# A change to a kernel

A Trainium2 kernel in raw Bass. Each change is traced through the code before it is run; then its result is given, and at the end why.

## The inputs

From the reference program:

~~~python
D_MODEL = 1024
BATCH = 1
SEQ = 256
DEPTH = 2
HGRN_HEADS = 4
HGRN_DIM = 128
HGRN_WIDTH = HGRN_HEADS * HGRN_DIM
RET_HEADS = 4
RET_DIM = 128
RET_WIDTH = RET_HEADS * RET_DIM
SWA_Q_HEADS = 8
SWA_KV_HEADS = 2
SWA_DIM = 64
SWA_Q_WIDTH = SWA_Q_HEADS * SWA_DIM
SWA_KV_WIDTH = SWA_KV_HEADS * SWA_DIM
WINDOW = 128
SWA_BLOCK = 128
N_BRANCHES = 3
CHUNK = 64
ROPE_THETA = 10000.0
N_MEM = 256
X_HEADS = 4
X_DIM = D_MODEL // X_HEADS
PEER_HEADS = 8
PEER_N_KEYS = 128
PEER_N_EXPERTS = PEER_N_KEYS * PEER_N_KEYS
PEER_TOPK = 16
PEER_QDIM = 256
PEER_HALF = PEER_QDIM // 2
PEER_TOK_BLOCK = 128
EPS = 1e-6
NEG_BIG = -1e30
TINY = 1e-30
IN_SIZES = (HGRN_WIDTH,) * 4 + (RET_WIDTH,) * 4 + (SWA_Q_WIDTH, SWA_KV_WIDTH, SWA_KV_WIDTH, N_BRANCHES * D_MODEL)
IN_COLS = int(sum(IN_SIZES))
IN_SPLITS = tuple(int(c) for c in np.cumsum(IN_SIZES)[:-1])
kernel_name = 'hybrid_hgrn2_retnet_swa_peer'
_drawn_inputs = setup_inputs
def setup_inputs(seed: int = 0) -> dict:
    key = jax.random.key(seed)
    ks = jax.random.split(key, 24)
    f32 = jnp.float32
    nrm = lambda k, shape, scale: jax.random.normal(k, shape, f32) * scale
    gain = lambda k, shape: 1.0 + 0.02 * jax.random.normal(k, shape, f32)
    offset = jax.random.randint(ks[2], (BATCH, 1), 0, 4096, dtype=jnp.int32)
    positions = offset + jnp.arange(SEQ, dtype=jnp.int32)[None, :]
    return {
        'x': nrm(ks[0], (BATCH, SEQ, D_MODEL), 1.0),
        'mem': nrm(ks[1], (BATCH, N_MEM, D_MODEL), 1.0),
        'positions': positions,
        'ln_mix': gain(ks[3], (DEPTH, D_MODEL)),
        'w_in': nrm(ks[4], (DEPTH, D_MODEL, IN_COLS), D_MODEL ** -0.5),
        'lb_param': nrm(ks[5], (DEPTH, HGRN_WIDTH), 1.0),
        'hgrn_norm': gain(ks[6], (DEPTH, HGRN_WIDTH)),
        'swa_sinks': nrm(ks[7], (DEPTH, SWA_Q_HEADS), 0.5),
        'w_br_hgrn': nrm(ks[8], (DEPTH, HGRN_WIDTH, D_MODEL), HGRN_WIDTH ** -0.5),
        'w_br_ret': nrm(ks[9], (DEPTH, RET_WIDTH, D_MODEL), RET_WIDTH ** -0.5),
        'w_br_swa': nrm(ks[10], (DEPTH, SWA_Q_WIDTH, D_MODEL), SWA_Q_WIDTH ** -0.5),
        'w_out': nrm(ks[11], (DEPTH, D_MODEL, D_MODEL), D_MODEL ** -0.5),
        'ln_xq': gain(ks[12], (DEPTH, D_MODEL)),
        'ln_xkv': gain(ks[13], (DEPTH, D_MODEL)),
        'w_xq': nrm(ks[14], (DEPTH, D_MODEL, D_MODEL), D_MODEL ** -0.5),
        'w_xk': nrm(ks[15], (DEPTH, D_MODEL, D_MODEL), D_MODEL ** -0.5),
        'w_xv': nrm(ks[16], (DEPTH, D_MODEL, D_MODEL), D_MODEL ** -0.5),
        'w_xo': nrm(ks[17], (DEPTH, D_MODEL, D_MODEL), D_MODEL ** -0.5),
        'ln_ffn': gain(ks[18], (DEPTH, D_MODEL)),
        'peer_wq': nrm(ks[19], (DEPTH, D_MODEL, PEER_HEADS * PEER_QDIM), D_MODEL ** -0.5),
        'peer_keys': nrm(ks[20], (DEPTH, 2, PEER_HEADS, PEER_N_KEYS, PEER_HALF), PEER_HALF ** -0.5),
        'peer_u': nrm(ks[21], (DEPTH, PEER_N_EXPERTS, D_MODEL), D_MODEL ** -0.5),
        'peer_v': nrm(ks[22], (DEPTH, PEER_N_EXPERTS, D_MODEL), PEER_HEADS ** -0.5),
        'ln_final': gain(ks[23], (D_MODEL,)),
    }
def setup_inputs(seed=0):
    import zlib
    import numpy as np
    out = dict(_drawn_inputs(seed))
    spreads = {}
    factors = {'swa_sinks': 4.165, 'ln_xq': 3.651, 'ln_xkv': 3.042, 'ln_final': 2.904}
    for name, (base, spread) in spreads.items():
        noise = np.random.default_rng([zlib.crc32(name.encode()), seed]).standard_normal(out[name].shape)
        drawn = base * np.exp(spread * noise) if base else spread * noise
        out[name] = jnp.asarray(drawn.astype(out[name].dtype))
    for name, factor in factors.items():
        out[name] = (out[name] * factor).astype(out[name].dtype)
    return out
~~~

## The kernel

This version passes the check below. Parts that the changes do not touch are left out, as marked.

~~~python
from contextlib import ExitStack
import numpy as np
import concourse.bass as bass
from concourse import mybir
ALU = mybir.AluOpType
ACT = mybir.ActivationFunctionType
AX = mybir.AxisListType
F32 = mybir.dt.float32
F32R = mybir.dt.float32r
BF16 = mybir.dt.bfloat16
I32 = mybir.dt.int32
U32 = mybir.dt.uint32
P = 128
D = 1024
KC = D // P
T = 256
NT = T // P
# ... lines 18 to 21 left out
HEADS = 4
SWA_DIM = 64
N_MEM = 256
# ... lines 25 to 28 left out
SLOTS = 4
# ... lines 30 to 42 left out
G_RQ, G_RK, G_RV, G_RG, G_SQ, G_SKV, G_HF, G_HQ, G_HI, G_HG = range(10)
G_GATE = 10
G_BR0, G_LATE, G_BR1, G_BR2 = 15, 16, 17, 18
G_BR = (G_BR0, G_BR1, G_BR2)
G_OUT, G_XK, G_XQ, G_XV, G_XO = 19, 21, 23, 25, 27
G_WQ = 29
G_AHEAD = 33
G_MAIN = G_AHEAD + AHEAD // SLOTS
N_MAIN = (NK - AHEAD) // 2
# ... lines 52 to 62 stand in the diff
def lay_constants():
    f = np.float32
    lin = np.arange(64, dtype=f) * (f(1) / f(63))
    lin[-1] = 1
    ret = (10000.0 ** (-lin.astype(np.float64))).astype(f)
# ... lines 68 to 96 left out
def build(nc, a):
    ctx = ExitStack()
    with ctx:
# ... lines 100 to 102 left out
        def sem(name):
            if name not in sems:
                sems[name] = ctx.enter_context(nc.semaphore(name))
            return sems[name]
        x = sb("x", [P, KC, T])
        ring = sb("ring", [P, SLOTS, D])
        w_hi = sb("w_hi", [P, SLOTS, D], F32R)
        w_lo = sb("w_lo", [P, SLOTS, D], F32R)
        h_r = sb("h_r", [P, 2, KC, T], F32R)
        with nc.sbuf_tensor("o_r", [P, 6144], F32R) as o_r:
# ... lines 113 to 115 left out
        ident = sb("ident", [P, P])
# ... lines 117 to 139 left out
        def part(at, *shape, dt=F32, of=arena):
            n = int(np.prod(shape)) // (2 if dt is BF16 else 1)
            v = of[:, at:at + n]
            if of is arena and dt is not F32:
                v = v.bitcast(dt)
            if len(shape) == 1:
                return v
            names = "abcd"[:len(shape)]
            return v.rearrange(f"p ({' '.join(names)}) -> p {' '.join(names)}",
                               **{k: n for k, n in zip(names, shape)})
        rq = part(0, HEADS, T)
        rk = part(1024, HEADS, T)
        rtmp = part(2048, HEADS, T)
        st = part(3072, HEADS, 3 * P)
        rv = part(4608, NT, 512)
        rg = part(5632, HEADS, T)
        rgs = part(6656, HEADS, T)
        hf = part(7680, HEADS, T)
        hq = part(8704, HEADS, T)
# ... lines 159 to 167 stand in the diff
        cosb = part(23552, 2, T)
        sinb = part(24064, 2, T)
        ang = part(2304, T)
        red = part(2816, T)
        posi = part(2816, T, dt=I32)
        rot = part(24576, 2, P)
        rrms = rq
# ... lines 175 to 192 left out
        xv = part(18688, NT, D)
# ... lines 194 to 221 left out
        mn_r = [part(0, KC, N_MEM, of=o_r), part(2048, KC, N_MEM, of=o_r)]
# ... lines 223 to 226 left out
        hr = [h_r[:, 0], h_r[:, 1]]
        gated_r = [part(0, 2, T, of=o_r), part(512, 2, T, of=o_r)]
        bank = ctx.enter_context(nc.psum_tensor("banks", [P, 8, 512], F32))
# ... lines 230 to 245 left out
        def pview(b, banks, pattern, **k):
            return bank[:, b:b + banks, :].rearrange("p b n -> p (b n)").rearrange(pattern, **k)
        def tile_out(n):
            return bank[:, 4 + n % 2, 0:T]
# ... lines 250 to 258 left out
        def bc(ap, axis, n):
            s = list(ap.shape)
            s.insert(axis, n)
            return ap.unsqueeze(axis).to_broadcast(s)
        def loaded(eng, g, s):
            eng.wait_ge(sem(f"slot{s}_loaded"), (g + 1) * 16)
        def used(eng, g, s):
            eng.wait_ge(sem(f"slot{s}_used"), g + 2)
        block = ctx.enter_context(nc.Block())
        @block.sync
        def _(sp):
            sp.dma_start(lbp, a["lb"]).then_inc(sem("lb_loaded"), 16)
            sp.dma_start(smalls[:, :, :], a["small"]).then_inc(sem("small_loaded"), 16)
            def load(g, s):
                sp.dma_start(ring[:, s, :], a["stream"][bass.ds(g * SLOTS + s, 1)].rearrange("a p n -> (a p) n")
                             ).then_inc(sem(f"slot{s}_loaded"), 16)
# ... lines 275 to 278 left out
            for dst, src in ((freq[:, :], a["c_freq"]), (ident[:, :], a["c_ident"]), (iota_f[:, :], a["c_iota"])):
                sp.dma_start(dst, src).then_inc(sem("consts"), 16)
# ... lines 281 to 328 left out
            for n in range(2 * NT):
                sp.wait_ge(sem("final"), n + 1)
                cols = slice(n % 2 * 512, n % 2 * 512 + 512)
                sp.dma_start(a["out"][bass.ds(n // 2, 1), :, cols].rearrange("a p d -> (a p) d"), y_rows[:, n // 2, cols]
                             ).then_inc(sem("stored"), 16)
            sp.wait_ge(sem("stored"), 2 * NT * 16)
# ... lines 335 to 346 left out
        def _(pe):
# ... lines 348 to 350 left out
            pe.sem_inc(sem("spread"), 2)
            for s in range(SLOTS):
                pe.sem_inc(sem(f"slot{s}_used"), 1)
# ... lines 354 to 373 left out
            for l in range(DEPTH):
                def ev(name, n=1, per=1):
                    pe.wait_ge(sem(name), l * per + n)
                def settle():
                    pe.sem_inc(sem("pe_settled"), 1)
                def wait_tile(g, s):
                    pe.wait_ge(sem(f"low{s}"), l * GROUPS + g + 1)
                def bank_free(n):
                    pe.wait_ge(sem("bank_free"), l * TILES + n + 1)
                def all_free(n):
                    pe.wait_ge(sem("bank_free"), l * TILES + n + 2)
                def product3(out, lhs, rhs, first, last):
                    pe.matmul(out, lhs[0], rhs[0], start=first, stop=False)
                    pe.matmul(out, lhs[0], rhs[1], start=False, stop=False)
                    return pe.matmul(out, lhs[1], rhs[0], start=False, stop=last)
                def weights(s, k):
                    return [w[:, s, k * P:(k + 1) * P] for w in (w_hi, w_lo)]
                def feature_tile(g, s, n, src, norm=None, pairs=None, parts=None):
                    wait_tile(g, s)
                    bank_free(n)
                    for k in range(KC):
                        if norm is not None:
                            ev("p_ready", norm * SLOTS + k // 2 + 1, 3 * SLOTS)
                        if parts:
                            ev(parts, k + 1, KC)
                        if pairs and k % 2 == 0:
                            ev(pairs, k // 2 + 1, KC // 2)
                        m = product3(tile_out(s), weights(s, k), [v[:, k, :] for v in src], k == 0, k == KC - 1)
                    m.then_inc(sem(f"slot{s}_used"), 1)
                def wide_tile(g, s, n, src, pairs=None):
                    wait_tile(g, s)
                    bank_free(n)
                    for k in range(KC):
                        if pairs and k % 2 == 0:
                            ev(pairs, k // 2 + 1, KC // 2)
                        hi, lo = weights(s, k)
# ... lines 410 to 428 stand in the diff
                def groups(g0, count, n0, tile, src):
                    settle()
                    with pe.Fori(0, count) as i:
                        group(g0 + i, n0 + i * SLOTS, tile, src)
                settle()
                for t in range(2 * SLOTS):
                    feature_tile(G_RQ + t // SLOTS, t % SLOTS, T_RQ + t, u_r, parts=None if t else "u_ready")
# ... lines 436 to 440 left out
                for n, src in enumerate((rq, rk)):
                    for j in range(2):
                        all_free(T_RQ + (HEADS if n == 0 else HEADS + 2 * j + 2))
                        m = pe.matmul(bank[:, 2 * n + j, :], rot[:, 0, :], src[:, 2 * j:2 * j + 2, :],
                                      start=True, stop=True)
                    m.then_inc(sem("ret_rotated"), 1)
                token_group(G_RV, T_RV, hr)
                group(G_RG, T_RG, feature_tile, hr)
                ev("ret_roped")
                for hd in range(HEADS):
                    pe.matmul(bank[:, hd, 0:2 * P], rk[:, hd, 0:P], rq[:, hd, :], start=True, stop=True)
# ... lines 452 to 461 stand in the diff
                        v = values[:, :, hd * P:(hd + 1) * P]
                        pe.matmul(o[:, 0:P], v[:, 0, :], st[:, hd, 0:P], start=True, stop=True)
                        pe.matmul(o[:, P:T], v[:, 0, :], st[:, hd, P:2 * P], start=True, stop=False)
                        m = pe.matmul(o[:, P:T], v[:, 1, :], st[:, hd, 2 * P:3 * P], start=False, stop=True)
                    return m
                ev("ret_decayed")
                weighted(rv, 6).then_inc(sem("ret_summed"), 1)
                all_free(T_HF)
                for j in range(2):
# ... lines 471 to 476 stand in the diff
                for j in range(2):
                    m = pe.matmul(bank[:, j, :], ones[:, :], rtmp[:, 2 * j:2 * j + 2, :], start=True, stop=True)
                m.then_inc(sem("ret_normsum"), 1)
                group(G_HQ, T_HQ, feature_tile, hr)
                def window_scores(half):
                    p0 = half * SWA_DIM
                    for j in range(4):
                        q = wqk[p0:p0 + SWA_DIM, j, :]
                        k = wqk[p0:p0 + SWA_DIM, 4, :]
# ... lines 486 to 488 left out
                def window_turn(half):
                    ev("win_probs", half + 1, 2)
                    for j in range(4):
                        for n in range(3):
                            m = pe.transpose(bank[:, j, n * P:(n + 1) * P], wp[:, j, n * P:(n + 1) * P], ident[:, :])
                    m.then_inc(sem("win_turned"), 1)
                def window_values(half):
                    ev("win_turned_out", half + 1, 2)
                    p0 = half * SWA_DIM
                    o = pview(6, 2, "p (h t) -> p h t", h=4)
                    for j in range(4):
                        v = wv[:, :, p0:p0 + SWA_DIM]
                        pe.matmul(o[p0:p0 + SWA_DIM, j, 0:P], v[:, 0, :], wpt[:, j, 0:P], start=True, stop=True)
                        pe.matmul(o[p0:p0 + SWA_DIM, j, P:T], v[:, 0, :], wpt[:, j, P:2 * P], start=True, stop=False)
                        m = pe.matmul(o[p0:p0 + SWA_DIM, j, P:T], v[:, 1, :], wpt[:, j, 2 * P:3 * P],
# ... lines 504 to 509 stand in the diff
                if l == 0:
                    rms_sums(square, KC, sem("mem_squared"), 1, bank[:, 6, 0:T]).then_inc(sem("mem_summed"), 1)
                feature_tile(G_HG, 0, T_HG, hr)
                window_turn(0)
                for s in range(1, SLOTS):
                    feature_tile(G_HG, s, T_HG + s, hr)
# ... lines 516 to 519 left out
                group(G_GATE, T_GATE, feature_tile, hr)
                for s in (0, 1):
                    feature_tile(G_GATE + 1, s, T_GATE + 4 + s, hr)
                feature_tile(G_GATE + 1, 2, T_GATE + 6, hr)
                window_turn(1)
                feature_tile(G_GATE + 1, 3, T_GATE + 7, hr)
# ... lines 526 to 547 left out
                def branch_group(b):
                    all_free(T_BR[b])
                    ev("branch_low", (1, 3, 4)[b], 4)
                    for s in range(SLOTS):
# ... lines 552 to 557 left out
                        m.then_inc(sem(f"slot{s}_used"), 1)
# ... lines 559 to 561 left out
                weighted(hi, 6).then_inc(sem("hgrn_summed"), 1)
# ... lines 563 to 573 left out
                for s in range(SLOTS):
                    if s == 2:
                        folded_sum(l * 2)
                    wide_tile(G_XK, s, T_XK + s, wide_r)
                group(G_XK + 1, T_XK + 4, wide_tile, wide_r)
                ev("p_ready", 2 * SLOTS, 3 * SLOTS)
                groups(G_XQ, 2, T_XQ, wide_tile, h_r)
                xs = four.rearrange("p b (c m) -> p (b c) m", c=2)
                for hd in range(XH):
                    all_free(T_XQ + 2 * hd + 2)
                    for t in range(NT):
# ... lines 585 to 588 left out
                token_group(G_XV, T_XV, mn_r)
                ev("x_probs")
                xt = four.rearrange("p b (c t) -> p b c t", c=2)
                for hd in range(XH):
                    for t in range(NT):
                        for c in range(2):
# ... lines 595 to 603 stand in the diff
                    for c in range(2):
                        m = pe.matmul(xs[:, k, :], xv[:, c, k * P:(k + 1) * P], xpt[:, k // 2, c, :],
                                      start=(c == 0), stop=(c == 1))
                    if k % 2:
                        m.then_inc(sem("x_summed"), 1)
                with pe.Fori(0, 2) as i:
                    for s in range(SLOTS):
                        wide_tile(G_XO + i, s, T_XO + i * SLOTS + s, wide_r, pairs=None if s else "xo_low")
                def key_scores(i, r):
                    pe.wait_ge(sem("bank_free"), l * TILES + T_WQ + (i * 2 + r + 1) * SLOTS + 2)
                    pe.wait_ge(sem("keys_out"), l * 4 + i * 2 + r + 1)
                    for t in range(NT):
                        for k in range(SLOTS):
                            m = pe.matmul(bank[:, 2 * r + t, k * P:(k + 1) * P],
                                          pq[:, r * SLOTS + k, t * P:(t + 1) * P],
                                          keys[:, bass.ds((i * 2 + r) * SLOTS + k, 1), :].rearrange("p a n -> p (a n)"),
# ... lines 620 to 636 left out
                def up(g, s, b, parity):
# ... lines 638 to 641 left out
                    m.then_inc(sem(f"slot{s}_used"), 1)
                def up_wide(g, s, b, parity):
                    wait_tile(g, s)
                    pe.wait_ge(sem("up_free"), l * NK + b + 1)
                    for k in range(KC):
                        hi, lo = weights(s, k)
                        pe.matmul(wide_out(parity), hi, h_r[:, :, k, :], start=(k == 0), stop=False)
                        m = pe.matmul(tile_out(parity), lo, hr[0][:, k, :], start=False, stop=(k == KC - 1))
                    m.then_inc(sem(f"slot{s}_used"), 1)
# ... lines 651 to 690 left out
                def down(g, s, n, parity):
                    wait_tile(g, s)
                    pe.wait_ge(sem("gated"), l * NK + n + 1)
                    for t in range(NT):
# ... lines 695 to 699 left out
                        m.then_inc(sem(f"slot{s}_used") if t else sem("down_half"), 1)
# ... lines 701 to 720 left out
        def _(act):
            def high_part(g, s):
                loaded(act, g, s)
                act.activation(w_hi[:, s, :], ring[:, s, :], ACT.Copy).then_inc(sem(f"high{s}"), 1)
            act.sem_inc(sem("bank_free"), 2)
            act.sem_inc(sem("up_free"), 2)
            act.sem_inc(sem("keys_out"), 2)
            act.sem_inc(sem("keys_read"), 2)
            act.sem_inc(sem("spread_free"), 2)
            for parity in range(2):
                act.sem_inc(sem(f"gates_kept{parity}"), 16)
# ... lines 732 to 737 left out
            def unscaled_high(b, gain):
                for k in (2 * b, 2 * b + 1):
                    act.activation(u_r[0][:, k, :], x[:, k, :], ACT.Copy, scale=gain[:, k:k + 1]).then_inc(sem("u_high"), 1)
# ... lines 741 to 754 left out
            for l in range(DEPTH):
                def ev(name, n=1, per=1):
                    act.wait_ge(sem(name), l * per + n)
                def copied(n):
                    act.wait_ge(sem("bank_free"), l * TILES + n + 2)
                def split_next(g, s):
                    used(act, l * GROUPS + g, s)
                    high_part(l * GROUPS + g + 1, s)
                def parts(src, dst, made, at, per, done):
                    ev(made, at, per)
                    act.activation(dst, src, ACT.Copy).then_inc(sem(done), 1)
                def pair_high(n, b):
                    parts(pair_of(b), hr[0][:, 2 * b:2 * b + 2, :], "p_made", n * SLOTS + b + 1, 3 * SLOTS, "p_high")
                for dst, src in ((posi, a["pos"].partition_broadcast(P).rearrange("p a t -> p (a t)")), (rot, a["c_rot"])):
                    act.dma_start(dst, src).then_inc(sem("rope_tables"), 16)
                split_next(-1, 3)
                take_root(l * 3, 0)
                for t in range(2 * SLOTS):
# ... lines 773 to 775 left out
                    if t == SLOTS:
                        for dst, src in ((decay, a["c_decay"]), (level_mask, a["c_level"]), (window, a["c_window"])):
                            act.dma_start(dst, src).then_inc(sem("tables"), 16)
                        act.dma_start(mem, a["mem"]).then_inc(sem("mem_loaded"), 16)
                def evac(g, s, dst):
                    used(act, l * GROUPS + g, s)
                    act.activation(dst, tile_out(s).rearrange("p (a t) -> p a t", a=dst.shape[1]), ACT.Copy
                                   ).then_inc(sem("bank_free"), 1)
                    high_part(l * GROUPS + g + 1, s)
                def evac_low(g, s, dst):
                    used(act, l * GROUPS + g, s)
                    act.activation(dst, wide_out(s)[:, 1:2, :], ACT.Copy).then_inc(sem("low_out"), 1)
                    high_part(l * GROUPS + g + 1, s)
                def evac_group(g, out, n0=0):
                    for s in range(SLOTS):
                        evac(g, s, out(n0 + s))
                def evac_groups(g0, count, out):
                    with act.Fori(0, count) as i:
                        evac_group(g0 + i, out, i * SLOTS)
                def pass_group(g):
                    for s in range(SLOTS):
# ... lines 797 to 833 stand in the diff
                               scale=1.0 / P).then_inc(sem("ret_rooted"), 1)
                evac_group(G_HQ, by_feature(hq))
                def window_exp(half, heads=range(4)):
                    ev("win_max", half + 1, 2)
                    for j in heads:
                        for t, (c0, c1) in enumerate(((0, P), (P, 3 * P))):
# ... lines 840 to 844 left out
                def window_turned(half):
                    ev("win_turned", half + 1, 2)
                    act.activation(wpt, bank[:, 0:4, 0:3 * P], ACT.Copy).then_inc(sem("win_turned_out"), 1)
                def window_out(half):
                    ev("win_summed", half + 1, 2)
                    p0 = half * SWA_DIM
                    act.activation(branch_r[0][p0:p0 + SWA_DIM, 1, :, :],
                                   pview(6, 2, "p (h t) -> p h t", h=4)[p0:p0 + SWA_DIM], ACT.Copy
                                   ).then_inc(sem("branch_high"), 1)
                if l == 0:
# ... lines 855 to 867 stand in the diff
                                   ).then_inc(sem("hgrn_sig"), 1)
                if l == 0:
                    act.wait_ge(sem("mem_summed"), 1)
                    act.activation(minv[:, :], bank[:, 6, 0:T], ACT.Sqrt, bias=eps[:, :], scale=1.0 / D
                                   ).then_inc(sem("mem_rooted"), 1)
                window_turned(0)
                evac_group(G_HG, by_feature(hg))
# ... lines 875 to 909 left out
                act.activation(hgs, hg, ACT.Sigmoid).then_inc(sem("hgrn_sig"), 1)
# ... lines 911 to 932 left out
                def square_of(k, n):
                    act.wait_ge(sem("bank_free"), l * TILES + n + k + 3)
                    act.activation(square[:, k, :] if k else fold, x[:, k, :], ACT.Square).then_inc(sem("squared"), 1)
                for k in range(KC):
# ... lines 937 to 940 left out
                    square_of(k, T_OUT)
                evac_low(G_XK, 0, by_feature(kT)(0))
                evac_low(G_XK, 1, by_feature(kT)(1))
                take_root(l * 3 + 1)
                evac_low(G_XK, 2, by_feature(kT)(2))
                for b in range(SLOTS):
                    pair_high(1, b)
                    if b == 0:
                        evac_low(G_XK, 3, by_feature(kT)(3))
                    if b == 2:
                        evac_low(G_XK + 1, 0, by_feature(kT)(4))
                act.dma_start(keys, a["keys"][bass.ds(l, 1)].rearrange("a p g n -> (a p) g n")
                              ).then_inc(sem("keys_loaded"), 16)
                for s in range(1, SLOTS):
                    evac_low(G_XK + 1, s, by_feature(kT)(SLOTS + s))
                with act.Fori(0, 2) as i:
                    for s in range(SLOTS):
                        evac_low(G_XQ + i, s, by_feature(xq)(i * SLOTS + s))
                ev("x_max")
# ... lines 960 to 980 stand in the diff
                    for s in range(SLOTS):
                        split_next(G_XO + i, s)
                        k = i * SLOTS + s
                        act.wait_ge(sem("bank_free"), l * TILES + T_XO + k + 3)
                        act.activation(v_r[0][:, k, :], x[:, k, :], ACT.Copy, scale=small[:, gains["ffn"] + k:gains["ffn"] + k + 1]
                                       ).then_inc(sem("v_high"), 1)
                        square_of(k, T_XO)
                take_root(l * 3 + 2)
                for b in range(SLOTS):
                    split_next(G_WQ, b)
                    pair_high(2, b)
                def scores_out(i, r):
                    act.wait_ge(sem("keys_scored"), l * 4 + i * 2 + r + 1)
                    act.wait_ge(sem("keys_read"), l * 4 + i * 2 + r + 1)
                    act.activation(kscore[:, r], bank[:, 2 * r:2 * r + 2, :].rearrange("p t (k n) -> p t k n", k=SLOTS),
                                   ACT.Copy).then_inc(sem("keys_out"), 1)
                for i in range(2):
                    if i:
                        evac(G_WQ + 2, 0, by_feature(pq)(0))
# ... lines 1000 to 1007 left out
                def gelu(g, s, parity, slot):
                    used(act, l * GROUPS + g, s)
                    act.activation(actv[:, slot, :] if isinstance(slot, int) else
                                   actv[:, bass.ds(slot, 1), :].rearrange("p a t -> p (a t)"),
                                   tile_out(parity), ACT.Gelu).then_inc(sem("up_free"), 1)
# ... lines 1013 to 1057 left out
                def up_low(i, r):
                    used(act, l * GROUPS + G_MAIN + i, 2 * r)
                    act.activation(low_half[:, r, :], wide_out(r)[:, 1, :], ACT.Copy).then_inc(sem("up_low"), 1)
                    high_part(l * GROUPS + G_MAIN + i + 1, 2 * r)
                def gelu_whole(n, r):
                    act.wait_ge(sem("up_whole"), l * (NK - AHEAD) + n + 1)
                    act.activation(actv[:, TURN + n, :] if isinstance(n, int) else
                                   actv[:, bass.ds(TURN + n, 1), :].rearrange("p a t -> p (a t)"),
                                   tile_out(r), ACT.Gelu).then_inc(sem("up_free"), 1)
# ... lines 1067 to 1122 left out
        def _(dve):
            chained = [0]
            def link(ins):
                chained[0] += 1
                ins.then_inc(sem("setup_chain"), 1)
                dve.wait_ge(sem("setup_chain"), chained[0])
# ... lines 1129 to 1138 left out
            dve.sem_inc(sem("lb_shifted"), 1)
# ... lines 1140 to 1151 left out
            def low_whole(g, s):
                dve.wait_ge(sem(f"high{s}"), g + 1)
                dve.tensor_tensor(w_lo[:, s, :], ring[:, s, :], w_hi[:, s, :], ALU.subtract).then_inc(sem(f"low{s}"), 1)
# ... lines 1155 to 1165 left out
            def fold_pair(l, b):
# ... lines 1167 to 1170 left out
                dve.tensor_tensor(o, o, square[:, 2 * b:2 * b + 2, :], ALU.add).then_inc(sem("folded"), 1)
# ... lines 1172 to 1179 left out
            for l in range(DEPTH):
                def link(ins):
                    chained[0] += 1
                    ins.then_inc(sem("chain"), 1)
                    dve.wait_ge(sem("chain"), chained[0])
                def ev(name, n=1, per=1):
                    dve.wait_ge(sem(name), l * per + n)
                def settle():
                    dve.sem_inc(sem("settled"), 1)
                def out_of_banks(n):
                    dve.wait_ge(sem("bank_free"), l * TILES + n + 2)
                def low_of(dst, src, hi, high, at, per, done):
                    ev(high, at, per)
                    dve.tensor_tensor(dst, src, hi, ALU.subtract).then_inc(sem(done), 1)
# ... lines 1194 to 1202 left out
                def angle(n, dst, quarter):
# ... lines 1204 to 1210 left out
                    dve.tensor_scalar(dst[:, n, :], red_p, -pi, None, ALU.max).then_inc(sem("angles"), 1)
                    ev("angles", 2 * n + (1 if quarter == 0 else 2), 4)
                def scaled_evac(g, s, dst):
                    used(dve, l * GROUPS + g, s)
                    dve.tensor_tensor(dst, tile_out(s), rinv[:, :], ALU.mult).then_inc(sem("bank_free"), 1)
# ... lines 1216 to 1230 left out
                low_whole(l * GROUPS, 3)
# ... lines 1232 to 1243 left out
                link(dve.tensor_scalar(ang, posf, freq[:, 0:1], None, ALU.mult))
                first_evac(5)
                pair_low(0, 3)
                angle(0, sinb, 0.0)
# ... lines 1248 to 1266 stand in the diff
                out_of_banks(T_SQ)
                ev("tables", 48, 48)
# ... lines 1269 to 1275 stand in the diff
                dve.tensor_tensor(rrms, rrms, rgs, ALU.mult).then_inc(sem("ret_out"), 1)
                low_of(branch_r[1][:, 0, :, :], rrms, branch_r[0][:, 0, :, :], "branch_high", 1, 4, "branch_low")
                mx2 = mx[:, :].rearrange("p (j t) -> p j t", t=2)
                def window_low(half):
                    p0 = half * SWA_DIM
                    low_of(branch_r[1][p0:p0 + SWA_DIM, 1, :, :],
                           pview(6, 2, "p (h t) -> p h t", h=4)[p0:p0 + SWA_DIM],
                           branch_r[0][p0:p0 + SWA_DIM, 1, :, :], "branch_high", 2 + half, 4, "branch_low")
                def window_softmax(half, between=None):
                    ev("win_scored", half + 1, 2)
                    link(dve.scalar_tensor_tensor(wp, bank[:, 0:4, 0:3 * P], SWA_DIM ** -0.5, bc(window, 1, 4),
                                                  ALU.mult, ALU.add))
                    link(dve.tensor_reduce(mx2[:, :, 0], wp[:, :, 0:P], AX.X, ALU.max))
                    link(dve.tensor_reduce(mx2[:, :, 1], wp[:, :, P:3 * P], AX.X, ALU.max))
                    sk = bc(sink[:, half * 4:half * 4 + 4], 2, 2)
                    link(dve.tensor_tensor(mx2, mx2, sk, ALU.max))
                    link(dve.tensor_tensor(esink[:, :].rearrange("p (j t) -> p j t", t=2), sk, mx2, ALU.subtract))
# ... lines 1293 to 1314 left out
                dve.sem_inc(sem("level_ready"), 1)
# ... lines 1316 to 1357 left out
                dve.sem_inc(sem("hgrn_scores"), 1)
# ... lines 1359 to 1361 left out
                def gate_branch(b, tiles=range(SLOTS)):
                    g0 = GATES_OF[b]
                    ev("gates_ready", b + 1, 3)
                    for s in tiles:
# ... lines 1366 to 1369 left out
                        if b == 0:
                            dve.tensor_tensor(o, y, g, ALU.mult).then_inc(sem("bank_free"), 1)
                        else:
                            dve.tensor_tensor(g, y, g, ALU.mult).then_inc(sem("bank_free"), 1)
# ... lines 1374 to 1376 left out
                            dve.tensor_tensor(mixed_end[s], mixed_end[s] if b == 2 else o, g, ALU.add).then_inc(sem("mixed_ready"), 1)
# ... lines 1378 to 1394 left out
                dve.tensor_tensor(hgo, summed, bc(rinv[:, :], 1, HEADS), ALU.mult).then_inc(sem("hgrn_out"), 1)
# ... lines 1396 to 1408 left out
                def add_wide(g, k):
# ... lines 1410 to 1412 left out
                    dve.tensor_tensor(o, o, tile_out(k), ALU.add).then_inc(sem("bank_free"), 1)
# ... lines 1414 to 1421 left out
                def add_low(n, dst):
                    ev("low_out", n + 1, 2 * KC)
                    k = n % KC
                    dve.tensor_tensor(dst[:, k, :], tile_out(k), dst[:, k, :], ALU.add).then_inc(sem("bank_free"), 1)
# ... lines 1426 to 1449 left out
                dve.tensor_tensor(xp, xp, bc(rsum[:, :], 2, N_MEM), ALU.mult).then_inc(sem("x_probs"), 1)
# ... lines 1451 to 1481 left out
                def top16(rows, read=None):
# ... lines 1483 to 1493 left out
                    if read:
                        dve.sem_inc(sem(read), 1)
# ... lines 1496 to 1505 left out
                for t in range(NT):
# ... lines 1507 to 1531 left out
                    for side in range(2):
# ... lines 1533 to 1536 left out
                        if t == NT - 1:
# ... lines 1538 to 1541 left out
                            dve.tensor_tensor(sel[:, side, 2, :].rearrange("p (h k) -> p h k", h=PH), cbest[:, side],
                                              bc(top_p[:, side * PH:(side + 1) * PH], 2, TOPK), ALU.mult).then_inc(sem("selected"), 1)
# ... lines 1544 to 1556 left out
                def spread_out(i, j, parity):
# ... lines 1558 to 1561 left out
                    dve.tensor_tensor(chunk, chunk, table[:, 1], ALU.add).then_inc(sem("spread_free"), 1)
                def low_part(g, s):
                    dve.wait_ge(sem(f"high{s}"), l * GROUPS + g + 1)
# ... lines 1565 to 1567 left out
                for i in range(MIXED):
                    dve.wait_ge(sem("sel_turned_out"), l * NT + i + 1)
# ... lines 1570 to 1601 left out
                def add_up(n, r):
                    dve.wait_ge(sem("up_low"), l * (NK - AHEAD) + n + 1)
                    dve.tensor_tensor(tile_out(r), tile_out(r), low_half[:, r, :], ALU.add).then_inc(sem("up_whole"), 1)
# ... lines 1605 to 1638 left out
                if l + 1 == DEPTH:
                    dve.wait_ge(sem("gfin_loaded"), 16)
                    for t in range(NT):
                        dve.wait_ge(sem("row_rooted"), t + 1)
                        link(dve.reciprocal(mx[:, t:t + 1], mx[:, t:t + 1]))
                        for half in range(2):
                            cols = slice(half * 512, half * 512 + 512)
# ... lines 1646 to 1670 left out
def kernel(x, mem, positions, ln_mix, w_in, lb_param, hgrn_norm, swa_sinks, w_br_hgrn, w_br_ret, w_br_swa, w_out,
           ln_xq, ln_xkv, w_xq, w_xk, w_xv, w_xo, ln_ffn, peer_wq, peer_keys, peer_u, peer_v, ln_final):
    import concourse.bacc as bacc
    from concourse.bass_utils import run_bass_kernel_spmd
    f = np.float32
    def by_chunk(v):
        v = np.asarray(v)
        return np.ascontiguousarray(v.reshape(v.shape[:-1] + (-1, P)).swapaxes(-1, -2))
# ... lines 1679 to 1684 stand in the diff
    for l in range(DEPTH):
        out = stream[l * GROUPS * SLOTS:(l + 1) * GROUPS * SLOTS]
        def put(g, t, s=0):
            out[g * SLOTS + s:g * SLOTS + s + len(t)] = t
        w = np.asarray(w_in[l])
# ... lines 1690 to 1700 stand in the diff
            put(G_BR[b], t)
        keys[l] = np.asarray(peer_keys[l]).transpose(3, 1, 0, 2).reshape(P, 2 * PH, NK)
        u = np.asarray(peer_u[l]).reshape(NK, NK, KC, P).transpose(1, 3, 2, 0).reshape(NK, P, D)
        v = np.asarray(peer_v[l]).reshape(NK, NK, D).transpose(1, 0, 2)
        put(G_AHEAD, np.roll(u[:AHEAD], TURN, axis=0))
        m = out[G_MAIN * SLOTS:G_TAIL * SLOTS].reshape(N_MAIN, SLOTS, P, D)
        m[:, 0::2] = u[AHEAD:].reshape(N_MAIN, 2, P, D)
        m[:, 1::2] = v[:NK - AHEAD].reshape(N_MAIN, 2, P, D)
        put(G_TAIL, v[NK - AHEAD:])
    small = np.concatenate(
        [by_chunk(v) for v in (ln_mix, ln_xq, ln_xkv, ln_ffn, hgrn_norm)]
        + [np.broadcast_to(np.asarray(swa_sinks)[:, None, :], (DEPTH, P, 8))], axis=2)
    arrays = {
        "x": np.ascontiguousarray(np.asarray(x)[0].reshape(T, KC, P).transpose(2, 1, 0)),
        "mem": np.ascontiguousarray(np.asarray(mem)[0].reshape(N_MEM, KC, P).transpose(2, 1, 0)),
        "pos": np.asarray(positions),
# ... lines 1717 to 1732 left out
~~~

## The check

Each version is built for the chip and then run in the instruction-level simulator with its race detector on. The run must end, and the outputs must be finite and agree with the reference within bounds. A version can fail by a data race, a semaphore race, a deadlock, NaN or inf, wrong values, a read of memory that it has not written, or a refusal by the build. The simulator fills memory that was never written with NaN and refuses most reads of bytes that still belong to an earlier tile. The race detector takes semaphore waits and drains, with what follows from them, as order. Queue order serves between TensorE's matmuls and transposes, except in the row-tile case below; on another engine it does not order a compute instruction's write after an earlier compute instruction's read, whatever the distance. It also counts as data races, when nothing orders them, two engines on one PSUM bank and 32-partition quadrant, reads included; two matmuls from different row tiles of one tiling mode into one bank and quadrant; and two Pool instructions in which different Q7 cores both read or both write the same 16 partitions, the cores being counted from each operand's start partition. A wait on an engine's compute instruction covers its earlier compute instructions. Most reads of SBUF or PSUM bytes last written under another tensor's name are refused, padding included.

## Change 1, to the kernel above

~~~diff
--- before.py
+++ after.py
@@ -52,11 +52,11 @@
 G_TAIL = G_MAIN + N_MAIN
 N_TAIL = AHEAD // SLOTS
 GROUPS = G_TAIL + N_TAIL
-T_RQ, T_RV, T_RG, T_SQ, T_SKV, T_HF, T_HQ, T_HI, T_HG, T_GATE = 0, 8, 12, 16, 20, 24, 28, 32, 36, 40
-T_LATE = 64
-T_BR = (60, 68, 72)
-T_OUT, T_XK, T_XQ, T_XV, T_XO, T_WQ, TILES = 76, 84, 92, 100, 108, 116, 132
-P_RV, P_SV, P_HI, P_XV, PAIRS = 0, 2, 3, 5, 9
+T_RQ, T_RV, T_RG, T_SQ, T_SKV, T_HF, T_HQ, T_HI, T_HG, T_GATE = 0, 8, 10, 14, 18, 20, 24, 28, 30, 34
+T_LATE = 58
+T_BR = (54, 62, 66)
+T_OUT, T_XK, T_XQ, T_XV, T_XO, T_WQ, TILES = 70, 78, 86, 94, 98, 106, 122
+P_RV, P_HI, P_XV, PAIRS = 0, 1, 2, 4
 SQUARES = KC + KC + KC // 2
 GATES_OF = (0, KC, 2 * KC)
 LEVELS = (0, 1, 2, 4, 8, 16, 32, 64, 128)
@@ -159,9 +159,9 @@
         hi = part(9728, NT, 512)
         hg = part(10752, HEADS, T)
         wqk = part(11776, 5, T)
-        wtmp = part(13056, 5, T)
         wv = part(14336, NT, P)
         gates = part(14592, 24, T)
+        sv_cols = part(20480, T)
         decay = part(20736, HEADS, 3 * P)
         level_mask = part(22272, 7, P, dt=I32)
         window = part(23168, 3 * P)
@@ -410,19 +410,20 @@
                         pe.matmul(wide_out(s), hi, src[:, :, k, :], start=(k == 0), stop=False)
                         m = pe.matmul(tile_out(s), lo, src[:, 0, k, :], start=False, stop=(k == KC - 1))
                     m.then_inc(sem(f"slot{s}_used"), 1)
-                def token_pair(g, s, n, src):
-                    wait_tile(g, s)
-                    wait_tile(g, s + 1)
-                    for t in range(NT):
-                        bank_free(n + t)
-                        for k in range(KC):
-                            m = product3(tile_out(t).rearrange("p (a n) -> p a n", a=2),
-                                         [v[:, k, t * P:(t + 1) * P] for v in src],
-                                         [w[:, s:s + 2, k * P:(k + 1) * P] for w in (w_hi, w_lo)], k == 0, k == KC - 1)
-                        m.then_inc(sem("token_half") if t == 0 else sem(f"slot{s}_used"), 1)
                 def token_group(g, n, src):
-                    for s in (0, 2):
-                        token_pair(g, s, n + s, src)
+                    for s in range(SLOTS):
+                        wait_tile(g, s)
+                        for t in range(NT):
+                            if s == 0:
+                                bank_free(n + t)
+                            for c in range(2):
+                                k = 2 * s + c
+                                m = product3(bank[:, 4 + t, :], [v[:, k, t * P:(t + 1) * P] for v in src],
+                                             [w[:, s, c * 512:(c + 1) * 512] for w in (w_hi, w_lo)], k == 0, k == KC - 1)
+                            if t:
+                                m.then_inc(sem(f"slot{s}_used"), 1)
+                            elif s == SLOTS - 1:
+                                m.then_inc(sem("token_half"), 1)
                 def group(g, n, tile, src):
                     for s in range(SLOTS):
                         tile(g, s, n + s, src)
@@ -452,10 +453,11 @@
                     m = pe.matmul(bank[:, hd, 2 * P:3 * P], rk[:, hd, P:T], rq[:, hd, P:T], start=True, stop=True)
                 m.then_inc(sem("ret_scored"), 1)
                 group(G_SQ, T_SQ, feature_tile, hr)
-                token_pair(G_SKV, 0, T_SKV, hr)
-                feature_tile(G_SKV, 2, T_SKV + 2, hr)
-                wait_tile(G_SKV, 3)
-                pe.sem_inc(sem("slot3_used"), 1)
+                for s in range(2):
+                    feature_tile(G_SKV, s, T_SKV + s, hr)
+                for s in range(2, SLOTS):
+                    wait_tile(G_SKV, s)
+                    pe.sem_inc(sem(f"slot{s}_used"), 1)
                 def weighted(values, out0):
                     for hd in range(HEADS):
                         o = pview(out0, 2, "p (h t) -> p h t", h=HEADS)[:, hd, :]
@@ -471,6 +473,9 @@
                     pe.matmul(bank[:, j, :], rot[:, 1, :], wqk[:, 2 * j:2 * j + 2, :], start=True, stop=True)
                 pe.matmul(bank[:, 2, 0:T], rot[:, 1, :], wqk[:, 4, :], start=True, stop=True
                           ).then_inc(sem("win_rotated"), 1)
+                for t in range(NT):
+                    m = pe.transpose(bank[:, 3, t * P:(t + 1) * P], sv_cols[:, t * P:(t + 1) * P], ident[:, :])
+                m.then_inc(sem("sv_turned"), 1)
                 group(G_HF, T_HF, feature_tile, hr)
                 ev("win_roped")
                 ev("ret_squared")
@@ -504,6 +509,7 @@
                                       start=False, stop=True)
                     m.then_inc(sem("win_summed"), 1)
                 ev("ret_rooted")
+                ev("sv_out")
                 window_scores(0)
                 token_group(G_HI, T_HI, hr)
                 ev("ret_out")
@@ -595,9 +601,9 @@
                             m = pe.transpose(xt[:, hd, c, t * P:(t + 1) * P],
                                              xp[:, hd * 2 + t, c * P:(c + 1) * P], ident[:, :])
                     m.then_inc(sem("x_turned"), 1)
-                token_group(G_XV + 1, T_XV + SLOTS, mn_r)
+                token_group(G_XV + 1, T_XV + NT, mn_r)
                 for k in range(KC):
-                    if k in (0, 6):
+                    if k in (0, 4):
                         all_free(T_XO - 2 if k == 0 else T_XO)
                     if k % 2 == 0:
                         ev("x_turned_out", k // 2 + 1, XH)
@@ -797,37 +803,39 @@
                         split_next(g, s)
                 def by_feature(dst):
                     return lambda n: dst[:, bass.ds(n, 1), :]
-                def evac_pair(g, s, pair, dst, cols=2 * P):
-                    ev("token_half", pair + 1, PAIRS)
-                    act.activation(dst(0), tile_out(0)[:, 0:cols], ACT.Copy).then_inc(sem("bank_free"), 1)
-                    used(act, l * GROUPS + g, s)
-                    act.activation(dst(1), tile_out(1)[:, 0:cols], ACT.Copy).then_inc(sem("bank_free"), 1)
-                    act.sem_inc(sem(f"slot{s + 1}_used"), 1)
-                    high_part(l * GROUPS + g + 1, s)
-                    high_part(l * GROUPS + g + 1, s + 1)
-                def evac_tokens(g, pair, dst, n0=0):
-                    for s in (0, 2):
-                        evac_pair(g, s, pair + s // 2,
-                                  lambda t: dst[:, t, bass.ds((n0 + s) * P, 2 * P)])
-                def rv_out(s):
-                    evac_pair(G_RV, s, P_RV + s // 2, lambda t: rv[:, t, s * P:(s + 2) * P])
-                rv_out(0)
+                def token_half(t, g, n, dst):
+                    if t == 0:
+                        ev("token_half", n + 1, PAIRS)
+                    else:
+                        used(act, l * GROUPS + g, SLOTS - 1)
+                    act.activation(dst(t), bank[:, 4 + t, :], ACT.Copy).then_inc(sem("bank_free"), 1)
+                    if t:
+                        high_part(l * GROUPS + g + 1, SLOTS - 1)
+                def token_halves(g, n, dst):
+                    for t in range(NT):
+                        token_half(t, g, n, dst)
+                ev("angles", 2, 4)
+                act.activation(sinb[:, 0, :], sinb[:, 0, :], ACT.Sin).then_inc(sem("trig"), 1)
+                act.activation(cosb[:, 0, :], cosb[:, 0, :], ACT.Sin).then_inc(sem("trig"), 1)
+                for s in range(SLOTS - 1):
+                    split_next(G_RV, s)
+                token_halves(G_RV, P_RV, lambda t: rv[:, t, :])
+                evac_group(G_RG, by_feature(rg))
                 ev("angles", 4, 4)
-                act.activation(sinb, sinb, ACT.Sin).then_inc(sem("trig"), 1)
-                act.activation(cosb, cosb, ACT.Sin).then_inc(sem("trig"), 1)
-                rv_out(2)
-                evac_group(G_RG, by_feature(rg))
+                act.activation(sinb[:, 1, :], sinb[:, 1, :], ACT.Sin).then_inc(sem("trig"), 1)
+                act.activation(cosb[:, 1, :], cosb[:, 1, :], ACT.Sin).then_inc(sem("trig"), 1)
                 copied(T_SQ)
                 act.activation(rgs, rg, ACT.Sigmoid).then_inc(sem("ret_sig"), 1)
                 evac_group(G_SQ, by_feature(wqk))
-                evac_pair(G_SKV, 0, P_SV, lambda t: wv[:, t, :], P)
-                evac(G_SKV, 2, wqk[:, 4:5, :])
+                evac(G_SKV, 0, sv_cols.rearrange("p (a t) -> p a t", a=1))
+                evac(G_SKV, 1, wqk[:, 4:5, :])
+                split_next(G_SKV, 2)
                 split_next(G_SKV, 3)
-                copied(T_SKV + 3)
-                act.sem_inc(sem("bank_free"), 1)
                 ev("ret_summed")
                 ro = pview(6, 2, "p (h t) -> p h t", h=HEADS)
                 act.activation(rtmp, ro, ACT.Square).then_inc(sem("ret_squared"), 1)
+                ev("sv_turned")
+                act.activation(wv, bank[:, 3, 0:2 * P].rearrange("p (t n) -> p t n", t=NT), ACT.Copy).then_inc(sem("sv_out"), 1)
                 evac_group(G_HF, by_feature(hf))
                 ev("ret_normsum")
                 act.activation(rrms, pview(0, 2, "p (h t) -> p h t", h=HEADS), ACT.Sqrt, bias=eps[:, :],
@@ -855,13 +863,14 @@
                     act.wait_ge(sem("mem_loaded"), 16)
                     act.activation(square, mem, ACT.Square).then_inc(sem("mem_squared"), 1)
                 parts(rrms, branch_r[0][:, 0, :, :], "ret_out", 1, 1, "branch_high")
-                def hi_out(s):
-                    evac_pair(G_HI, s, P_HI + s // 2, lambda t: hi[:, t, s * P:(s + 2) * P])
                 def gate_out(q):
                     evac(G_GATE + q // SLOTS, q % SLOTS, gates[:, q:q + 1, :])
-                hi_out(0)
+                split_next(G_HI, 0)
                 window_exp(0)
-                hi_out(2)
+                split_next(G_HI, 1)
+                token_half(0, G_HI, P_HI, lambda t: hi[:, t, :])
+                split_next(G_HI, 2)
+                token_half(1, G_HI, P_HI, lambda t: hi[:, t, :])
                 copied(T_HI)
                 for n, (dst, src, scale) in enumerate(((cum, hf, 1.0), (kin, hf, -1.0), (qin, hq, 1.0))):
                     act.activation(dst, src.rearrange("p h t -> p (h t)"), ACT.Sigmoid, scale=scale
@@ -960,21 +969,19 @@
                 xs = four.rearrange("p b (c m) -> p (b c) m", c=2)
                 for c in range(8):
                     if c == 4:
-                        ev("token_half", P_XV + 1, PAIRS)
-                        act.activation(xv[:, 0, 0:2 * P], tile_out(0), ACT.Copy).then_inc(sem("bank_free"), 1)
+                        split_next(G_XV, 0)
                     act.activation(xp[:, c, :], xs[:, c, :], ACT.Exp, bias=negm[:, c:c + 1],
                                    scale=(2 * P) ** -0.5, accum_out=rsum[:, c:c + 1]).then_inc(sem("x_exp"), 1)
-                used(act, l * GROUPS + G_XV, 0)
-                act.activation(xv[:, 1, 0:2 * P], tile_out(1), ACT.Copy).then_inc(sem("bank_free"), 1)
-                act.sem_inc(sem("slot1_used"), 1)
-                for s in (0, 1):
-                    high_part(l * GROUPS + G_XV + 1, s)
-                evac_pair(G_XV, 2, P_XV + 1, lambda t: xv[:, t, 2 * P:4 * P])
+                split_next(G_XV, 1)
+                split_next(G_XV, 2)
+                token_halves(G_XV, P_XV, lambda t: xv[:, t, 0:512])
                 for hd in range(XH):
                     ev("x_turned", hd + 1, XH)
                     act.activation(xpt[:, hd], bank[:, hd, :].rearrange("p (c t) -> p c t", c=2), ACT.Copy
                                    ).then_inc(sem("x_turned_out"), 1)
-                evac_tokens(G_XV + 1, P_XV + 2, xv, SLOTS)
+                for s in range(SLOTS - 1):
+                    split_next(G_XV + 1, s)
+                token_halves(G_XV + 1, P_XV + 1, lambda t: xv[:, t, 512:1024])
                 for b in range(4):
                     parts(xs[:, 2 * b:2 * b + 2, :], xo_r[0][:, 2 * b:2 * b + 2, :], "x_summed", b + 1, 4, "xo_high")
                 for i in range(2):
@@ -1248,19 +1255,19 @@
                 first_evac(6)
                 first_evac(7)
                 angle(0, cosb, 0.25)
+                def rope(dst, rotated, n, tiles):
+                    link(dve.tensor_tensor(rotated, rotated, bc(sinb[:, n, :], 1, tiles), ALU.mult))
+                    link(dve.tensor_tensor(dst, dst, bc(cosb[:, n, :], 1, tiles), ALU.mult))
+                    return dve.tensor_tensor(dst, dst, rotated, ALU.add)
+                out_of_banks(T_RV)
+                ev("trig", 2, 4)
+                ev("ret_rotated", 1, 2)
+                link(rope(rq, pview(0, 2, "p (h t) -> p h t", h=HEADS), 0, HEADS))
+                ev("ret_rotated", 2, 2)
+                rope(rk, pview(2, 2, "p (h t) -> p h t", h=HEADS), 0, HEADS).then_inc(sem("ret_roped"), 1)
                 link(dve.tensor_scalar(ang, posf, freq[:, 1:2], None, ALU.mult))
                 angle(1, sinb, 0.0)
                 angle(1, cosb, 0.25)
-                def rope(dst, rotated, tmp, n, tiles):
-                    link(dve.tensor_tensor(tmp, rotated, bc(sinb[:, n, :], 1, tiles), ALU.mult))
-                    link(dve.tensor_tensor(dst, dst, bc(cosb[:, n, :], 1, tiles), ALU.mult))
-                    return dve.tensor_tensor(dst, dst, tmp, ALU.add)
-                out_of_banks(T_RV)
-                ev("trig", 2, 2)
-                ev("ret_rotated", 1, 2)
-                link(rope(rq, pview(0, 2, "p (h t) -> p h t", h=HEADS), rtmp, 0, HEADS))
-                ev("ret_rotated", 2, 2)
-                rope(rk, pview(2, 2, "p (h t) -> p h t", h=HEADS), rtmp, 0, HEADS).then_inc(sem("ret_roped"), 1)
                 ev("ret_sig")
                 link(dve.tensor_tensor(rgs, rgs, rg, ALU.mult))
                 ev("ret_scored")
@@ -1269,7 +1276,8 @@
                 dve.tensor_tensor(st, bank[:, 0:4, 0:3 * P], decay, ALU.mult).then_inc(sem("ret_decayed"), 1)
                 out_of_banks(T_HF)
                 ev("win_rotated")
-                rope(wqk, pview(0, 3, "p (h t) -> p h t", h=6)[:, 0:5, :], wtmp, 1, 5).then_inc(sem("win_roped"), 1)
+                ev("trig", 4, 4)
+                rope(wqk, pview(0, 3, "p (h t) -> p h t", h=6)[:, 0:5, :], 1, 5).then_inc(sem("win_roped"), 1)
                 ev("ret_rooted")
                 link(dve.reciprocal(rrms, rrms))
                 link(dve.tensor_tensor(rrms, rrms, pview(6, 2, "p (h t) -> p h t", h=HEADS), ALU.mult))
@@ -1679,6 +1687,8 @@
     def tiles(w):
         rows, cols = w.shape
         return w.reshape(rows // P, P, cols // P, P).transpose(2, 1, 0, 3).reshape(cols // P, P, -1)
+    def token_tiles(w):
+        return w.reshape(SLOTS, 2, P, -1, 512).transpose(3, 0, 2, 1, 4).reshape(-1, P, D)
     stream = np.empty((DEPTH * GROUPS * SLOTS, P, D), f)
     keys = np.empty((DEPTH, P, 2 * PH, NK), f)
     pair = np.concatenate([np.r_[j * SWA_DIM:(j + 1) * SWA_DIM, (j + 4) * SWA_DIM:(j + 5) * SWA_DIM] for j in range(4)])
@@ -1690,11 +1700,13 @@
         hq, hf, hi, hg, rq, rk, rv, rg, sq, sk, sv, gl = np.split(w, np.cumsum([512] * 9 + [P, P]), axis=1)
         gl = np.roll(gl, -D, axis=1)
         late = (GATES_OF[2] + SLOTS) * P
-        for g, part in ((G_RQ, rq), (G_RK, rk), (G_RV, rv), (G_RG, rg), (G_SQ, sq[:, pair]), (G_HF, hf), (G_HQ, hq),
-                        (G_HI, hi), (G_HG, hg), (G_GATE, gl[:, :late]), (G_LATE, gl[:, late:]), (G_XK, w_xk[l]), (G_XV, w_xv[l]), (G_OUT, w_out[l]),
+        for g, part in ((G_RQ, rq), (G_RK, rk), (G_RG, rg), (G_SQ, sq[:, pair]), (G_HF, hf), (G_HQ, hq),
+                        (G_HG, hg), (G_GATE, gl[:, :late]), (G_LATE, gl[:, late:]), (G_XK, w_xk[l]), (G_OUT, w_out[l]),
                         (G_XQ, w_xq[l]), (G_XO, w_xo[l]), (G_WQ, peer_wq[l])):
             put(g, tiles(np.asarray(part)))
-        for s, part in enumerate((sv, sv, sk, sk)):
+        for g, part in ((G_RV, rv), (G_HI, hi), (G_XV, w_xv[l])):
+            put(g, token_tiles(np.asarray(part)))
+        for s, part in enumerate((sv, sk, sk, sk)):
             put(G_SKV, tiles(part), s)
         for b, part in enumerate((w_br_ret[l], np.asarray(w_br_swa[l])[pair], w_br_hgrn[l])):
             t = tiles(np.asarray(part)).reshape(4, 2, P, 512).transpose(0, 2, 1, 3).reshape(4, P, D)
~~~

### Trace

1. Hunks in order.
   - T_ offsets shrink and TILES goes 132→122. P_RV, P_HI, P_XV, PAIRS become 0, 1, 2, 4.
   - `wtmp` goes and `sv_cols` appears at 20480.
   - PE `token_group` accumulates into whole banks 4 and 5 over four slots.
   - SKV becomes two feature tiles plus two skipped slots.
   - Two transposes go into bank 3 (`sv_turned`), and `ev("sv_out")` precedes `window_scores(0)`.
   - XV+1 starts at T_XV+NT, and the sum guard is at k 0 and 4.
   - ACT gets `token_half`, Sin in two halves, the `wv` copy, and new HI and XV evacuations.
   - DVE `rope` works in place in PSUM, with `angle(1)` after the first ropes. `trig` becomes 4 per layer.
   - Host: `token_tiles`, and SKV order sv, sk, sk, sk.

2. Tile counts. RQ/RK take 8, RV 2 (8, 9), RG 10-13, SQ 14-17, SKV 18-19, HF 20-23, HQ 24-27, HI 28-29, HG 30-33, GATE 34. The later offsets move by 6, up to XV = 94. XV holds 2+2 tiles, so XO = 98, WQ = 106, TILES = 122. Every base is even, so `tile_out(s)` parity still matches n. ACT's increments up to HF, plus DVE's 8 first evacuations, are 8+2+4+4+2 = 20. The old bare `sem_inc(sem("bank_free"), 1)` is gone along with its tile. Counts agree.

3. `token_group` for RV. At s=0, t=0, `bank_free(8)` needs value 9, i.e. 7 evacuations beyond the initial 2; t=1 needs 8. At s=0, k is 0 and 1, and start is true at k=0 only. At s=3, k is 6 and 7, and stop is at 7. Could two open groups clear each other's bits? The Trainium skill's PSUM page makes the zero region one bank by the written quadrants; the groups sit in banks 4 and 5, so they are independent. Output is 512 fp32, exactly one bank.

4. Slot release in that group. `slot{s}_used` is incremented at t=1 of each s, after both reads of the slot. ACT runs `split_next` for slots 0-2 and `high_part` for slot 3 after `used(..., SLOTS - 1)`. That is one increment and one refill per slot. `token_half` rises once per group in the order RV, HI, XV, XV+1; waits are l*4+1 through l*4+4. ACT reads bank 4 while PE finishes bank 5: different banks. The next write to bank 4 waits for `bank_free`. Closed.

5. Weight layout. In `reshape(SLOTS, 2, P, -1, 512)`, row = (2s+c)*128+p. After the transpose the tile is (block, s) with columns c*512+j. PE takes `w[:, s, c*512:(c+1)*512]` with k = 2s+c. For XV, block 1 fills tiles 4-7 = G_XV+1 and goes to columns 512:1024. Matches.

6. SKV skip. Could `pe.sem_inc(sem("slot2_used"), 1)` land before the SQ matmul's increment of that semaphore? A sequencer increment does not wait for the engine. But `wait_tile(G_SKV, 2)` needs low2, which needs ACT's high part, which waited for the SQ use. The increments are ordered and the low reader of `w_hi` is done. Same for slot 3. Data for slots 2 and 3 is sk, so nothing uninitialised.

7. `sv_cols`, 20480 to 20736, overlaps gates tile 23 and the end of `xv` (18688+2048 = 20736). It is written by `evac(G_SKV, 0, ...)`. PE reads it after `all_free(T_HF)`, value 22 in layer 0, which includes that evacuation. Gates tile 23 is evacuated later by ACT, past waits on PE work behind the transposes. Layer 0's `xv` reads lie before `x_summed`, long awaited by ACT. All are views of the arena, so the name holds. Other arena users there stand in lines left out.

8. Transposes into bank 3. Earlier content was read by DVE's `st` product, awaited as `ret_decayed` inside the path to `weighted(rv, 6)`. Input is features by tokens; output is tokens by features, which is `wv[:, t, :]`. ACT waits `sv_turned`, copies, increments `sv_out`. PE writes banks 0-3 again in `window_scores(0)` only after `sv_out`; the ones sums between use banks 0 and 1. The window rope touches banks 0, 1 and half of 2, so it does not meet the transposes or ACT's read.

9. Rope in PSUM. `tensor_tensor(rotated, rotated, sin)` has one PSUM input and an fp32 PSUM output, legal by the PSUM page. Product and cosine product are linked, so the sum reads finished values. For rq, DVE works on banks 0 and 1 after `ret_rotated` 1 while PE may write banks 2 and 3. For rk it waits for 2. PE's next write of banks 0-3 follows `ret_roped`. In the window case, DVE's write over banks it read for `st` is ordered through `ret_decayed`, PE and `win_rotated`.

10. Moving `angle(1)`. Old rope used `rtmp` (2048-3072), which covers `ang` at 2304 and `red` at 2816; would the late angle read spoiled bytes? Rope no longer writes there. The next `rtmp` writer is ACT's Square after `ret_summed`, which follows `ret_decayed`, issued after `angle(1)`. The position of `posf` is in lines left out.

11. Sin halves. `angles` waits are l*4+2 and l*4+4; `trig` rises 2 then 2 and DVE waits 2 and 4 of 4. ACT's first two Sins touch index 0, and DVE writes index 1 only after `trig` 2: ordered, and disjoint besides. `ang` is rewritten only after `angle` has waited on its own completion.

12. Deadlock. ACT waits angles 2, which needs DVE's first evacuations, for which the high parts precede. It then drains RV and RG, and waits angles 4. DVE reaches that after trig 2 (given) and `ret_rotated` (PE before RV). PE waits `ret_roped` after RG, which ACT evacuates before angles 4. In HI, ACT waits slot 0 used; PE has 28 evacuations free and `sv_out` already given. `window_exp(0)` needs scores issued before HI. No cycle.

13. XV. ACT at c=4 waits slot 0 of G_XV; PE started it after the scores. XV+1 needs evacuation 95 for t=0, then 96; ACT supplies both before `x_turned`. The sums read xv columns k*128. k=0..3 need 96 evacuations = T_XO-2, and k=4..7 need 98 = T_XO. Both guards match the new halves, where the old one split at k=6.

14. Weighing. Every printed count, bank and wait closes. The riskiest new access is ACT's read of bank 3 for `wv` against the window scores, closed by `ev("sv_out")`. What remains is arena aliasing at 20480 and `posf` in lines not printed. The forecast is a pass.

Verdict before the run: it passes the check (chance of passing: 84 in 100).

### Result

The version passed the check. It also gave the right result on a Trainium2 chip.

## Why change 1 passed

A near version deadlocked:

~~~text
DeadlockException: Deadlock detected!
simulate(): machine quiescent with 48 timeline(s) still parked — deadlock:
  core 0 I-12559: parked on SemWait { wait: SyncWait { sync_type: semaphore, id: 129, ant_name: Some("slot0_used"), wait_mode: sem_ge_imm, wait_value: Some(28), wait_reg: None }, receive_overhead_ns: 4 }
  core 0 I-15387: parked on SemWait { wait: SyncWait { sync_type: semaphore, id: 227, ant_name: Some("xo_high"), wait_mode: sem_ge_imm, wait_value: Some(1), wait_reg: None }, receive_overhead_ns: 7 }
[cut]
~~~

From that version to this one:

~~~diff
--- before.py
+++ after.py
@@ -602,5 +602,5 @@
                                              xp[:, hd * 2 + t, c * P:(c + 1) * P], ident[:, :])
                     m.then_inc(sem("x_turned"), 1)
-                token_group(G_XV + 1, T_XV + SLOTS, mn_r)
+                token_group(G_XV + 1, T_XV + NT, mn_r)
                 for k in range(KC):
                     if k in (0, 4):
~~~

The change gives a token group two evacuations instead of four, so every tile number handed to `bank_free` after the first such group had to shrink with it. The easiest place to miss is the second XV group. `T_XV` is 94. `bank_free` starts at 2, and tiles 0 to 95 are evacuated before that group, so it stands at 98 in layer 0. `token_group(G_XV + 1, T_XV + NT, mn_r)` waits for 97, then 98, and both are reached.

With `T_XV + SLOTS` the tile is 98 and the first wait is for 99. It stands at s = 0, t = 0, before any matmul of the group. The next increments come from `token_halves(G_XV + 1, P_XV + 1, ...)`, which ACT reaches after `split_next(G_XV + 1, s)`. That call waits for `slot0_used` at 26 + 2 = 28, the value in the message, and PE raises it to 28 only inside this group. So PE and ACT wait on each other. The `xo_high` wait for 1 is likely DVE's, further down the chain, since ACT raises `xo_high` after these copies. PE's own parked wait is likely in the cut part. The rule comes from the code: a semaphore wait needs increments that do not depend on it. The message confirms the stall.

The trace in hindsight. The forecast was right. Step 13 decided it: "XV+1 needs evacuation 95 for t=0, then 96" recounts as waits for 97 and 98 over the initial 2, with the 95th and 96th evacuations, those of the first XV group, supplied by ACT before it waits for `x_turned`. Its guards at k = 0 and 4 also recount, to 98 and 100. Step 12 says "No cycle" and leaves the XV cycle to step 13, which names the supplier. Step 7 rests on left-out lines for the late gate tiles and other arena users, step 10 for `posf`; the pass settles both doubts for the simulator, and the correct chip result agrees.

To carry over. When a change alters how many evacuations a group makes, recount each tile number passed to later waits, including offsets inside a call such as `T_XV + NT`, against the increments that can occur before that wait.
